# A change to a kernel

A Trainium2 kernel in raw Bass. Each change is traced through the code before it is run; then its result is given, and at the end why.

## The inputs

From the reference program:

~~~python
D_MODEL = 2048
BATCH = 1
SEQ = 256
DEPTH = 2
N_A_LAYERS = DEPTH // 2
N_B_LAYERS = DEPTH - N_A_LAYERS
RMS_EPS = 1e-6
L2_EPS = 1e-6
NEG_INF = -1e30
FORCE_SCORE = 1e4
GDN_QK_HEADS = 16
GDN_V_HEADS = 32
GDN_HEAD_DIM = 128
GDN_QK_DIM = GDN_QK_HEADS * GDN_HEAD_DIM
GDN_V_DIM = GDN_V_HEADS * GDN_HEAD_DIM
GDN_CONV_DIM = 2 * GDN_QK_DIM + GDN_V_DIM
GDN_CONV = 4
GDN_CHUNK = 64
GDN_IN_DIM = GDN_CONV_DIM + GDN_V_DIM + 2 * GDN_V_HEADS
NSA_HEADS = 16
NSA_KV_GROUPS = 4
NSA_HEADS_PER_GROUP = NSA_HEADS // NSA_KV_GROUPS
NSA_HEAD_DIM = 128
NSA_Q_DIM = NSA_HEADS * NSA_HEAD_DIM
NSA_IN_DIM = NSA_Q_DIM + 3 * NSA_HEADS
NSA_KV_DIM = 6 * NSA_KV_GROUPS * NSA_HEAD_DIM
CMP_BLOCK = 32
CMP_STRIDE = 16
CMP_HIDDEN = 256
SEL_BLOCK = 64
SEL_COUNT = 16
WINDOW = 512
Q_BLOCK = 128
SEL_RATIO = SEL_BLOCK // CMP_STRIDE
SEL_OVERLAP_W = (1.0, 2.0, 2.0, 2.0, 1.0)
FFN_HIDDEN = -(-8 * D_MODEL // (3 * 256)) * 256
kernel_name = "yoco_gdn_nsa_hybrid"
~~~

The reference program's inputs, by name, type and shape:

~~~text
x: float32 [1, 256, 2048]
mixer_norm_g: float32 [2, 2048]
ffn_norm_g: float32 [2, 2048]
ffn_w_gate_up: float32 [2, 2048, 11264]
ffn_w_down: float32 [2, 5632, 2048]
gdn_w_in: float32 [1, 2048, 12352]
gdn_conv_w: float32 [1, 4, 8192]
gdn_a_log: float32 [1, 32]
gdn_dt_bias: float32 [1, 32]
gdn_out_norm_g: float32 [1, 128]
gdn_w_out: float32 [1, 4096, 2048]
kv_norm_g: float32 [2048]
kv_w: float32 [2048, 3072]
cmp_pos: float32 [32, 128]
cmp_w1_k: float32 [4096, 256]
cmp_w2_k: float32 [256, 128]
cmp_w1_v: float32 [4096, 256]
cmp_w2_v: float32 [256, 128]
nsa_w_in: float32 [1, 2048, 2096]
nsa_w_out: float32 [1, 2048, 2048]
final_norm_g: float32 [2048]
~~~

## The kernel

This version passes the check below. Parts that the changes do not touch are left out, as marked.

~~~python
import concourse.bass as bass
from concourse import mybir
from contextlib import ExitStack
P = 128
SEQ, DM = 256, 2048
NT = SEQ // P
KT = DM // P
COLS = 512
CHK = 4
CHUNK = CHK * COLS
PIECE = CHUNK // 2
WS = 4
HEADS = 32
GROUPS = 8
FFN_H = 5632
FBLK = FFN_H // COLS
KVG = 4
# ... lines 18 to 20 left out
RAWS = 4
# ... lines 22 to 26 left out
B_FFN0 = C_GDN
B_KV = B_FFN0 + C_FFN
B_CMP = B_KV + C_KV
# ... lines 30 to 41 stand in the diff
O_END = 2 * CHUNKS + 2 * MORE
def surplus(o):
    return MORE * ((o >= O_KV - 8) + (o >= O_END - 8))
# ... lines 45 to 75 left out
    if it not in GDN_PIECES:
# ... lines 77 to 87 left out
    for it in sorted(GDN_PIECES):
# ... lines 89 to 98 left out
    return ACCS.get((it, part, n), 0) if isinstance(it, int) and it in GDN_PIECES else GDN_ACC.get(part, 0)
# ... lines 100 to 253 left out
def att_run(part, g, lo=0, hi=8):
# ... lines 255 to 287 left out
    def __init__(self, start, lists, lo=0, hi=0, body=()):
        self.start, self.lo, self.hi = dict(start), lo, hi
        self.per = {k: sum(q == k for q, _ in body) for k in start}
        self.base, self.index = {}, {}
# ... lines 292 to 305 left out
        pair, at = self.index[key][name]
# ... lines 307 to 328 left out
    for at in range(16):
# ... lines 330 to 344 left out
        for kind in kinds.split():
# ... lines 346 to 365 left out
FFN1 = Phase(NORM4.end, {0: ffn_uses(True, False), 1: ffn_uses(True, True), FBLK - 1: ffn_uses(True, True),
                         FBLK: ffn_uses(False, True)}, 2, FBLK - 1, ffn_uses(True, True))
class Chain:
# ... lines 369 to 374 left out
    def loop(self, lo, hi, per, body):
        base = self.n
# ... lines 377 to 381 left out
def build(nc, stream, consts, params, tails, w2, gfin, x, xt, out):
    f32, f32r = mybir.dt.float32, mybir.dt.float32r
    ALU, ACT, AX = mybir.AluOpType, mybir.ActivationFunctionType, mybir.AxisListType
    MUL, ADD, SUB = ALU.mult, ALU.add, ALU.subtract
# ... lines 386 to 390 left out
    def sb(name, shape, dt=f32):
        return ctx.enter_context(nc.sbuf_tensor(name, shape, dt))
# ... lines 393 to 396 left out
    with ctx:
        RAW = sb("RAW", [P, RAWS, PIECE])
        W_HI, W_LO = (sb(n, [P, WS, PIECE], f32r) for n in ("W_HI", "W_LO"))
        X_HI, X_LO = (sb(n, [P, KT * SEQ], f32r) for n in ("X_HI", "X_LO"))
        A_HI, A_LO, B_HI, B_LO = (sb(n, [P, CHK * SEQ], f32r) for n in ("A_HI", "A_LO", "B_HI", "B_LO"))
        H = sb("H", [P, NT, DM])
        K, PRM = sb("K", [P, K_END]), sb("PRM", [P, A_END])
        GA, GP, CW, SM = sb("GA", [P, GROUPS * GW]), sb("GP", [P, GW]), sb("CW", [P, 32]), sb("SM", [P, 24])
# ... lines 405 to 410 stand in the diff
        def w(off, n):
            return WORK[:, off:off + n]
# ... lines 413 to 428 left out
        def every(at, n=8):
# ... lines 430 to 437 left out
        VN, QK1 = sb("VN", [P, 1024]), sb("QK1", [P, 512])
        vin = [VN[:, u * P:(u + 1) * P] for u in range(8)]
        cq, cv, qkn, vb, E, ES, N, AT, UF, zs = [w(2064 + 1024 * i, 1024) for i in range(10)]
        S, kd = w(2064 + 10240, 512), w(2064 + 10752, 512)
        tailraw = w(7 * 1024, 1024)
        XT = w(2064, KT * SEQ)
# ... lines 444 to 451 stand in the diff
        kT = [w(576, 1024), w(1600, 1024)]
        vS = [w(2624, 1024), w(3648, 1024)]
# ... lines 454 to 456 left out
        BLOCKS = [((TR, UR), (NR, YQ)), ((A_HI, A_LO), (B_HI, B_LO))]
# ... lines 458 to 468 left out
        (in_head, in_const, in_masks, sm_zero, x_first, tail_in, w2_in, fin_in, pad_zero, hi_ready, lo_ready, w_used, x_hi, sumsq, rstd, tail_hi, tail_lo,
# ... lines 470 to 473 left out
         t_done, m1_out, mix, silu_f, hid_done, z_step, z_hi, z_lo, act_lo, cmp_out, h_sum) = (sem(n) for n in (
# ... lines 475 to 482 left out
        raw_full = [sem(f"raw_full{i}") for i in range(RING)]
# ... lines 484 to 490 left out
        def gdn_c(it):
            counts = {n: len(gdn_slots(n)) for n in range(GROUPS + 2)}
            return sum(counts[n] for n in range(it)) if isinstance(it, int) else it * 32 + (counts[0] + counts[1] - 64)
        def gdn_pieces(it):
            slots = gdn_slots(it if isinstance(it, int) else 2)
            return {hs: (*slots[hs], h) for h, hs in enumerate(sorted(slots))}
        def gdn_act(g):
            return (B_HI, B_LO) if isinstance(g, int) and g == GROUPS - 2 else (A_HI, A_LO)
# ... lines 499 to 505 stand in the diff
            if kind == "d" and wrap:
                tile, sem_, n = raw_piece(piece), raw_full[piece % RAWS], 4 * (FBLK - 1) + piece // RAWS + 1
                return tile, sem_, 16 * n + ffn_loads(base)
            s = piece % RING
            tile = RAW[:, s, :] if s < RAWS else raw_more[s - RAWS]
            n = it * 64 + (64 * (wrap - 1) + 16 * (piece // RING + 1))
            return tile, raw_full[s], n + (ffn_loads(base) if s < RAWS else 64 * (FBLK - 1) * (base == B_FFN1))
        def ffn_loads(base):
            return (2 * base + 16) * (16 // RAWS) - (32 * (FBLK - 1) if base == B_FFN1 else 0)
# ... lines 515 to 524 stand in the diff
            return O_ATT + 1 + [p for it in ATT_PIECES for p in it].index(("out", g, 7))
        def raw_piece(h):
            return RAW[:, h % RAWS, :]
        def products(pe, c, h, acc, hi, lo, first, last, base=0):
            pe.wait_ge(lo_ready, c + (h + 1))
            for q in range(2):
                for t in range(NT):
                    dst = ACC[acc][:, t * COLS:(t + 1) * COLS]
                    at = (base + 2 * (h % 2) + q) * SEQ + t * P
                    wh, wl = (b[:, h % WS, q * COLS:(q + 1) * COLS] for b in (W_HI, W_LO))
                    nc.tensor.matmul(dst, hi[:, at:at + P], wh, start=first and h % 2 == 0 and q == 0, stop=False)
                    nc.tensor.matmul(dst, hi[:, at:at + P], wl, start=False, stop=False)
                    m = nc.tensor.matmul(dst, lo[:, at:at + P], wh, start=False, stop=last and h % 2 == 1 and q == 1)
            m.then_inc(w_used, 1)
# ... lines 539 to 554 left out
        def tail_tensor(pe, nth, n):
            wait_past(pe, side_out[0], n)
            pe.wait_ge(tail_lo, nth + 1)
# ... lines 558 to 592 left out
        def gdn_step_tensor(pe, name, p, g, it):
# ... lines 594 to 627 left out
            elif name == "kkqk":
                pe.wait_ge(qkn_done, g + 1)
                qk3 = qkn.rearrange("p (of n) -> p of n", of=2)
                for t in range(NT):
                    for hq in range(2):
                        a, to = hq * SEQ + t * P, (t * 2 + hq) * 2 * P
# ... lines 634 to 697 left out
        def gdn_tensor(pe, it):
            c, pieces = gdn_c(it), gdn_pieces(it)
            first, last = (isinstance(it, int) and it == n for n in (0, GROUPS + 1))
# ... lines 701 to 719 left out
            if last:
                norm_tensor(pe, NORM1, 3, (gdn_acc(it, "out", 7), GDN.after("out3", it)))
        def three(dst, hi, lo, wh, wl, start, stop):
# ... lines 723 to 751 stand in the diff
            first = isinstance(it, int) and it == 0
            final_ = isinstance(it, int) and it == FBLK
            for k in range(8 if first else 0):
                if k % 4 == 0:
                    pe.wait_ge(acc_out[k // 4], ph.before("up" if k else "gate", it))
                if k < 4:
# ... lines 758 to 769 stand in the diff
                    pe.wait_ge(side_out[0], ph.before("hid_t", 0))
                    pe.wait_ge(acc_out[1], ph.after("up", 0))
                    turn(by_block(hid), 0)
            for k in range(0 if first else 4):
                pe.wait_ge(acc_out[k % 2], ph.before(f"down{k}", it))
                if k == 0:
                    pe.wait_ge(act_lo, it + (FBLK if ph is FFN1 else 0))
                if k == (2 if isinstance(it, int) and it == FBLK - 1 else 3) and not final_:
# ... lines 778 to 784 stand in the diff
                norm_tensor(pe, nxt, 3, (1, ph.after("down3", it)))
        def kv_tensor(pe):
            for i, (kind, s, k) in enumerate(KV_CHUNKS):
# ... lines 788 to 809 left out
        def compress_products(pe, kv, i, j):
# ... lines 811 to 813 left out
            for half in range(2):
                h, k = 2 * i + half, 2 * j + half
                pe.wait_ge(lo_ready, O_KV + h + 1)
                for q in range(4):
                    n = (4 * k + q) % 16
                    both = BLOCKS[kv][k // 4][n // 8][:, n % 8 * 120:n % 8 * 120 + P]
                    wh, wl = (b[:, h % WS, q * 256:(q + 1) * 256] for b in (W_HI, W_LO))
# ... lines 821 to 823 left out
                m.then_inc(w_used, 1)
        def hidden_turn(pe):
            pe.wait_ge(cmp_out, 2)
            pe.wait_ge(side_out[0], KV.before("hid_t", 0))
# ... lines 828 to 833 left out
        def second_products(pe):
            pe.wait_ge(side_out[1], KV.before("w2", 0))
            pe.wait_ge(side_out[0], KV.after("hid_t", 0))
# ... lines 837 to 931 left out
                norm_tensor(pe, NORM4, 3, (1, ATTN.after(f"out{KVG - 1}3", it)))
        def split_hi(act, c, h):
# ... lines 934 to 940 stand in the diff
        def take_out(act, p, n, dst, src=None, func=ACT.Copy, **more):
            act.wait_ge(side_full[p], n)
            nc.scalar.activation(dst, SIDE[p][:, :] if src is None else src, func, **more).then_inc(side_out[p], 1)
        def stripe_out(acc, dst, scale, func=ACT.Copy):
# ... lines 945 to 948 left out
        def norm_scalar(act, norm, nth, r, gain):
            act.wait_ge(side_full[r % 2], norm.after(f"norm{r}", 0))
            if norm is NORM3:
                act.wait_ge(w_used, kv_done("kv", 5, r))
            for q in range(4):
                kt = 4 * r + q
# ... lines 955 to 963 left out
        def squares(act, nth, ready, to):
# ... lines 965 to 967 left out
            for t in range(NT):
                if not ready:
                    act.wait_ge(x_in[t], 16)
                if t:
                    act.wait_ge(sumsq, 2 * nth + 1)
                nc.scalar.activation(to[t], H[:, t, :], ACT.Square, accum_out=sumsq_c[:, t:t + 1]).then_inc(sumsq, 1)
        def act_in_scalar(act, p, n, used, gain=1.0, to=None):
            act.wait_ge(w_used, used)
            act.wait_ge(side_full[p], n)
            nc.scalar.activation((to or A_HI)[:, :], SIDE[p][:, :], ACT.Copy, scale=gain).then_inc(act_hi, 1)
        def pairs64(buf):
            return buf[:, :].rearrange("p (k two n) -> p k two n", two=2, n=64)
        def tail_scalar(act, nth, raw):
            act.wait_ge(tail_in, 16 * nth + 16)
# ... lines 982 to 984 left out
        def gdn_step_scalar(act, name, p, g, it, used):
# ... lines 986 to 1004 left out
            elif name in ("qk_t", "v_t"):
                nth, dst = (1, cv) if name == "v_t" else (0, cq)
                wait_past(act, conv_done, g * 4 + 2 * nth)
                wait_past(act, qkn_done, g + nth)
                if nth == 0:
                    nc.scalar.activation(CW[:, :], PRM[:, ds(g * 32 + A_CONV, 32)], ACT.Copy).then_inc(cw_ready, 1)
# ... lines 1011 to 1110 left out
        def gdn_scalar(act, it):
            c, pieces = gdn_c(it), gdn_pieces(it)
            first, last = (isinstance(it, int) and it == n for n in (0, GROUPS + 1))
# ... lines 1114 to 1117 left out
            for hs in range(32):
# ... lines 1119 to 1123 left out
                if part in ("qk", "v", "z") and n == 7:
                    act.wait_ge(w_used, c + (h + 1))
                    if first:
                        act.wait_ge(rstd, 1)
                    if part == "z":
                        wait_past(act, o_scaled, LATE_Z if isinstance(it, int) and it == GROUPS else it)
# ... lines 1130 to 1141 left out
        def stripe_squares(act, ph, k):
            act.wait_ge(acc_out[k % 2], ph.after(f"down{k}", FBLK))
            for t in range(NT):
                nc.scalar.activation(fin_junk[:, (2 * k + t) * COLS:(2 * k + t + 1) * COLS],
# ... lines 1146 to 1156 stand in the diff
                act.wait_ge(full, n)
                if kind == "21":
# ... lines 1159 to 1171 stand in the diff
            first, last, final_ = (isinstance(it, int) and it == n for n in (0, FBLK - 1, FBLK))
            late = FBLK - 1 if ph is FFN1 else 0
            for k in range(8 if first else 0):
                for half in range(2):
# ... lines 1176 to 1178 left out
                    else:
                        ffn_hi(act, ph, base, ob, 1, h + WS - 16)
                if k == 3:
                    act.wait_ge(w_used, c + 8)
                    act.wait_ge(acc_out[1], ph.before("up", it))
                    act.wait_ge(rstd, nrm)
# ... lines 1185 to 1195 stand in the diff
                ffn_hi(act, ph, base, ob, it, e + WS)
                if e == 1 and isinstance(it, int) and it == 1:
                    take_out(act, 0, ph.after("hid_t", 0), hid_t)
                    act.wait_ge(side_out[0], ph.after("hid_t", 0))
                    nc.scalar.activation(A_HI[:, :], hid_t, ACT.Copy).then_inc(act_hi, 1)
            for k in range(0 if first else 4):
# ... lines 1202 to 1205 left out
                if k == (2 if last else 3) and not final_:
                    take_out(act, 0, ph.after("hid_t", it), hid_t)
                    if last:
# ... lines 1209 to 1215 stand in the diff
                        ffn_hi(act, ph, base, ob, it, e + WS)
                if final_ and nxt and k:
                    norm_scalar(act, nxt[0], nxt[1], k - 1, nxt[2])
                if final_ and not nxt and k:
# ... lines 1220 to 1228 left out
            if not final_:
                act.wait_ge(side_out[0], ph.after("hid_t", it))
                nc.scalar.activation(A_HI[:, :], hid_t, ACT.Copy).then_inc(act_hi, 1)
# ... lines 1232 to 1234 left out
            else:
                stripe_squares(act, ph, 3)
                act.wait_ge(rstd, 5)
                for half in range(2):
                    part = hn[:, 1, half * 1024:(half + 1) * 1024]
                    nc.scalar.activation(part, part, ACT.Copy, scale=rstd_c[:, 1:2]).then_inc(y_act, 1)
        def kv_scalar(act):
            act.wait_ge(rstd, 3)
            for i, (kind, s, k) in enumerate(KV_CHUNKS):
# ... lines 1244 to 1247 left out
                if kind == "kv" and k == 3:
                    act.wait_ge(w_used, kv_done(kind, s, k))
# ... lines 1250 to 1254 left out
                for kv in range(2):
                    if (kind, s, k) == HC_OUT[kv]:
                        act.wait_ge(w_used, kv_done("cmp", kv, 3))
                        nc.scalar.activation(hc[0:120, kv * 256:(kv + 1) * 256],
                                             SIDE[1][0:120, kv * COLS:kv * COLS + 256], ACT.Copy).then_inc(cmp_out, 1)
                if (kind, s, k) == HID_AT:
                    take_out(act, 0, KV.after("hid_t", 0), rows64(hcT), rows64(SIDE[0][:, 0:256]), ACT.Silu)
                if (kind, s, k) == W2_AT:
                    act.wait_ge(side_full[1], KV.after("w2", 0))
                    nc.scalar.activation(kcT[:, 0:60], SIDE[1][:, 0:60], ACT.Copy)
                    nc.scalar.activation(vc, SIDE[1][0:CB, COLS:2 * COLS], ACT.Copy).then_inc(side_out[1], 1)
# ... lines 1266 to 1272 left out
        def blocks_hi(act, kv):
            act.wait_ge(w_used, O_KV)
# ... lines 1275 to 1342 left out
        def norm_vector(dve, norm, nth, r, gain):
            dve.wait_ge(x_hi, 4 * nth + r + 1)
            for q in range(4):
                kt = 4 * r + q
# ... lines 1347 to 1351 left out
        def add_to_h(dve, n, acc, stripe):
            dve.wait_ge(w_used, n)
            dst = H[:, :, stripe * COLS:(stripe + 1) * COLS]
            nc.vector.tensor_tensor(dst, dst, tiles2(ACC[acc][:, :]), ADD).then_inc(acc_out[acc], 1)
        def act_in_vector(dve, p, nth, gain=None, to=None):
            dve.wait_ge(act_hi, nth)
            to_hi, to_lo = to or (A_HI, A_LO)
            hi = to_hi[:, :].bitcast(f32)
# ... lines 1360 to 1376 left out
        def conv(link, dst, nth, blocks, taps):
            for tap in taps:
                for b in blocks:
                    wc = CW[:, 16 * nth + 4 * b + tap:16 * nth + 4 * b + tap + 1]
                    d, src = dst[:, b * SEQ:(b + 1) * SEQ], cin[:, b, tap:tap + SEQ]
# ... lines 1382 to 1424 left out
        def gdn_step_vector(dve, link, name, p, g, it):
# ... lines 1426 to 1432 left out
            elif name[:5] == "conv_":
                nth, half, part = name[5:-2] == "v", int(name[-2]), "ab".index(name[-1])
# ... lines 1435 to 1455 left out
            elif name == "kkqk":
# ... lines 1457 to 1459 left out
                for of, buf in ((1, N), (0, AT)):
                    src = pairs[:, :, of, :].unsqueeze(2).broadcast_to([P, 4, 2, P])
# ... lines 1462 to 1504 left out
            elif name == "nw":
# ... lines 1506 to 1508 left out
                nc.vector.tensor_tensor(units(NR[:, :]), units(UF), every(K_ID), ADD).then_inc(side_out[p], 1)
            elif name == "ru":
                dve.wait_ge(side_full[p], n)
                nc.vector.tensor_tensor(UF, UR[:, :].bitcast(f32), side[:, :], ADD).then_inc(side_out[p], 1)
# ... lines 1513 to 1536 left out
        def gdn_vector(dve, link, it):
            c, pieces = gdn_c(it), gdn_pieces(it)
            first, last = (isinstance(it, int) and it == n for n in (0, GROUPS + 1))
            for hs in range(32):
# ... lines 1541 to 1544 left out
                if part in ("out", "old") and n % 2:
                    add_to_h(dve, c + (h + 1), gdn_acc(it, part, n), n // 2)
                    if part == "out" and n > 1 and last:
                        norm_vector(dve, NORM1, 1, n // 2 - 1, 1)
                for name, p, w_ in gdn_steps(it, hs):
                    gdn_step_vector(dve, link, name, p, it - 1 if w_ == SOLVE else it, it)
                if part:
# ... lines 1552 to 1559 stand in the diff
            if kind == "21":
                nc.vector.tensor_tensor(lo[:, 0:COLS], raw[:, COLS:2 * COLS], hi[:, 0:COLS], SUB).then_inc(lo_ready, 1)
            else:
# ... lines 1563 to 1577 stand in the diff
                i = nc.vector.tensor_tensor(tiles2(t13), tiles2(b11_22),
                                            b12_21[:, 0:COLS].unsqueeze(1).broadcast_to([P, 2, COLS]), ADD)
            else:
                dve.wait_ge(t_done, done + n)
                a = (t13 if n == 1 else t24)[:, 0:COLS]
                b = (b11_22 if n == 1 else b12_21)[:, COLS:2 * COLS]
                i = nc.vector.tensor_tensor(t24[:, (n - 1) * COLS:n * COLS], a, b, ADD)
# ... lines 1585 to 1598 stand in the diff
                nc.vector.tensor_tensor(z5, a21, a22, SUB).then_inc(z_step, 1)
                nc.vector.tensor_tensor(z7, a11, a21, SUB)
                dve.wait_ge(z_step, n + 2)
                nc.vector.tensor_tensor(z6, a11, z5, SUB).then_inc(z_step, 1)
# ... lines 1603 to 1612 stand in the diff
            nth = 1 if ph is FFN1 else 0
            late = (FBLK - 1) * nth
            for k in range(8 if first else 0):
                token_sums(dve, ph, norm, nth, k)
                if k == 7:
                    dve.wait_ge(acc_out[0], ph.after("gate", it))
                    dve.wait_ge(w_used, c + 16)
# ... lines 1620 to 1624 left out
                for half in range(2):
                    h = 2 * k + half
                    if h + WS < 16:
# ... lines 1628 to 1648 stand in the diff
                    nc.vector.tensor_tensor(c_add[:, COLS:1024], m5, dif, ADD)
                    dve.wait_ge(mix, it + late)
                    nc.vector.tensor_tensor(c_add[:, 1024 + COLS:2048], m5, c_add[:, 1024:1024 + COLS],
                                            SUB).then_inc(acc_out[1], 1)
# ... lines 1653 to 1659 stand in the diff
                if k == 1 and not final_:
                    for t in range(NT):
                        up = c_sum[:, t * 1024:(t + 1) * 1024].rearrange("p (h two n) -> p h two n", h=2, two=2)[:, :, 1, :]
                        to, by = (b[:, t * COLS:(t + 1) * COLS].rearrange("p (h n) -> p h n", h=2) for b in (hid, sg))
                        dve.wait_ge(silu_f, 2 * it + (2 * late + t - 1))
# ... lines 1665 to 1675 stand in the diff
                        ffn_lo(dve, ph, base, ob, it, e + WS)
                if k == 2 and isinstance(it, int) and it == FBLK - 1:
                    hid_lo(FBLK, B_HI, B_LO)
                if final_ and nxt and k:
# ... lines 1680 to 1700 left out
        def blocks_vector(dve, kv, half):
            src = kvT[kv].rearrange("p (g n r) -> p g n r", g=KVG, r=16)
# ... lines 1703 to 1739 left out
        def att_step_vector(dve, link, name, p, g, it):
            n = ATTN.after(f"{name}{g}", it) if p is not None else None
            b = "ab".find(name[-1])
            if name == "gates_f":
# ... lines 1744 to 1747 left out
                for t in range(NT):
                    for br in range(3):
                        src = gsig[:, t * 48 + br * 16:t * 48 + br * 16 + 16].rearrange("p (g h) -> p g h", h=4)
# ... lines 1751 to 1813 left out
        def rstd_pool(pool, link, nth):
            pool.wait_ge(sumsq, 2 * nth + 2)
# ... lines 1816 to 1831 left out
        def _(sp):
            def load_xt(r):
                cols = slice(4 * r * SEQ, 4 * (r + 1) * SEQ)
                sp.dma_start(XT[:, cols], xt[:, cols]).then_inc(xt_in[r], 16)
            def load_piece(chunk, k):
                at = k % 2 * PIECE
                sp.dma_start(RAW[:, k % RAWS, :], stream[chunk][:, at:at + PIECE]).then_inc(raw_full[k % RAWS], 16)
            sp.dma_start(PRM[:, :], params).then_inc(in_head, 16)
# ... lines 1840 to 1847 left out
            for t in range(NT):
                sp.dma_start(H[:, t, :], x[t * P:(t + 1) * P, :]).then_inc(x_in[t], 16)
            sp.dma_start(K[:, 0:K_EARLY], consts[:, 0:K_EARLY]).then_inc(in_const, 16)
            sp.dma_start(tailraw, tails[:, 0:KT * 64]).then_inc(tail_in, 16)
            for k in range(RAWS):
                sp.wait_ge(lo_ready, k + 1)
                load_piece(2 + k // 2, RAWS + k)
            sp.dma_start(K[:, K_EARLY:], consts[:, K_EARLY:]).then_inc(in_masks, 16)
            def feed(first, end, more=0):
                with sp.Fori(2 * first // RAWS, 2 * end // RAWS) as i:
                    for k in range(RAWS):
                        sp.wait_ge(lo_ready, i * RAWS + (k - RAWS + 1 + more))
                        load_piece(i * (RAWS // 2) + k // 2, k)
            def feed_ffn(base, ob):
                def next_piece(it, p, free):
                    tile, full, _ = raw_at(base, 1, 0, "", p)
                    sp.wait_ge(lo_ready, ffn_c(ob, it) + free)
                    at = p % 2 * PIECE
                    sp.dma_start(tile, stream[it * 12 + (base - 4 + p // 2)][:, at:at + PIECE]).then_inc(full, 16)
                free = [p - RING + 1 for p in range(RING)] + [RAW_FREE[p] + 1 for p in range(24 - RING)]
                for p in range(24):
                    next_piece(1, p, p - RAWS + 1 if p < RAWS else free[p])
                with sp.Fori(2, FBLK) as it:
# ... lines 1871 to 1877 stand in the diff
            feed(B_KV, B_KV + 8, MORE)
            sp.wait_ge(w_used, O_KV)
            sp.wait_ge(sumsq, 6)
            sp.dma_start(w2s, w2).then_inc(w2_in, 16)
            sp.dma_start(tailraw2, tails[:, KT * 64:]).then_inc(tail_in, 16)
            feed(B_KV + 8, B_FFN1 + 8, MORE)
            feed_ffn(B_FFN1, O_FFN1)
            sp.dma_start(gfs, gfin).then_inc(fin_in, 16)
            for half in range(2):
                cols = slice(half * 1024, (half + 1) * 1024)
                sp.wait_ge(y_dve, half + 1)
                sp.dma_start(out[0:P, cols], hn[:, 0, cols]).then_inc(out_done, 16)
                sp.wait_ge(y_act, half + 1)
                sp.dma_start(out[P:SEQ, cols], hn[:, 1, cols]).then_inc(out_done, 16)
            sp.wait_ge(out_done, 16 * 4)
        @block.tensor
        def _(pe):
# ... lines 1895 to 1898 left out
                gdn_tensor(pe, it)
            gdn_tensor(pe, LATE_Z)
# ... lines 1901 to 1907 stand in the diff
            ffn_tensor(pe, FFN0, O_FFN0, NORM1, FBLK - 1, None)
            ffn_tensor(pe, FFN0, O_FFN0, NORM1, FBLK, NORM2)
            kv_tensor(pe)
# ... lines 1911 to 1917 stand in the diff
            ffn_tensor(pe, FFN1, O_FFN1, NORM4, FBLK - 1, None)
            ffn_tensor(pe, FFN1, O_FFN1, NORM4, FBLK, None)
        @block.scalar
        def _(act):
# ... lines 1922 to 1952 left out
        def _(dve):
# ... lines 1954 to 1956 left out
            dve.memset(YQ[:, :].bitcast(f32), 0.0).then_inc(pad_zero, 1)
# ... lines 1958 to 1979 left out
            done = GROUPS + FBLK + KVG
# ... lines 1981 to 1987 left out
        def _(pool):
# ... lines 1989 to 2043 left out
    at = 0
# ... lines 2045 to 2051 left out
    for it in range(GROUPS + 2):
# ... lines 2053 to 2079 left out
    for kind, s, k in KV_CHUNKS:
# ... lines 2081 to 2093 left out
        for nth in range(2):
# ... lines 2095 to 2126 left out
~~~

## The check

Each version is built for the chip and then run in the instruction-level simulator with its race detector on. The run must end, and the outputs must be finite and agree with the reference within bounds. A version can fail by a data race, a semaphore race, a deadlock, NaN or inf, wrong values, a read of memory that it has not written, or a refusal by the build. The simulator fills memory that was never written with NaN and refuses most reads of bytes that still belong to an earlier tile.

## Change 1, to the kernel above

~~~diff
--- before.py
+++ after.py
@@ -30,12 +30,24 @@
 B_ATT = B_CMP + C_CMP
 B_FFN1 = B_ATT + C_ATT
 CHUNKS = B_FFN1 + C_FFN
-FFN_PIECE = {"11": 0, "21": 1, "13": 0, "24": 0, "pa": 2, "pb": 3}
-FFN_ORDER = 4 * ["11 21 13 24 pa pb"]
-FFN_OPS = [(kind, j, 4 * j + FFN_PIECE[kind]) for j in range(4) for kind in FFN_ORDER[j].split()] +     [("d", n, 16 + n) for n in range(8)]
+SEVEN, PLAIN = (0, 1, 2, 4, 5, 6), (3, 7)
+FFN_PAIRS = range(8)
+FFN_PIECE = {"11": 0, "21": 1, "13": 0, "24": 0, "pa": 0, "pb": 1}
+FFN_OPS = [(kind, q, 2 * q + FFN_PIECE[kind]) for q in FFN_PAIRS
+           for kind in ("11 21 13 24" if q in SEVEN else "pa pb").split()] + [("d", n, 16 + n) for n in range(8)]
 FFN_AT = {op[:2]: e for e, op in enumerate(FFN_OPS)}
-RAW_FREE = [FFN_AT[kind, j] for j in range(4) for kind in ("11", "21", "pa", "pb")] + [24 + n for n in range(8)]
-MORE = 8 * (FBLK - 1)
+UPS, PER = len(FFN_OPS) - 8, len(FFN_OPS)
+PRODUCTS = {"11": (("m1", "a11", 0), ("c12", "z3", 1)), "21": (("c11", "a12", 0),),
+            "13": (("m5", "z5", 0), ("m7", "z7", 1)), "24": (("m6", "z6", 0), ("c21", "a22", 1)),
+            "pa": (("c11", "a11", 0), ("c21", "a21", 0), ("c12", "a12", 1), ("c22", "a22", 1)),
+            "pb": (("c12", "a11", 0), ("c22", "a21", 0), ("c11", "a12", 1), ("c21", "a22", 1))}
+UP_SUMS = [(e, i, to[0]) for e in range(UPS) for i, to in enumerate(PRODUCTS[FFN_OPS[e][0]])]
+SUM_FIRST = {to: (e, i) for e, i, to in reversed(UP_SUMS)}
+SUM_LAST = {to: (e, i) for e, i, to in UP_SUMS}
+SUM_LAG = {q: 1 if q - 1 in SEVEN else 0 for q in SEVEN}
+RAW_FREE = [FFN_AT[kind, q] + SUM_LAG.get(q, 0) for q in FFN_PAIRS
+            for kind in (("11", "21") if q in SEVEN else ("pa", "pb"))] + [UPS + n for n in range(8)]
+MORE = (PER - 24) * (FBLK - 1)
 RING = 6
 O_FFN0 = 2 * B_FFN0
 O_KV, O_CMP, O_ATT, O_FFN1 = [2 * b + MORE for b in (B_KV, B_CMP, B_ATT, B_FFN1)]
@@ -405,6 +417,7 @@
         GS = sb("GS", [P, 8])
         TR, UR, NR, YQ, YB = (sb(n, [P, 1024], f32r) for n in ("TR", "UR", "NR", "YQ", "YB"))
         UQ, UB, NQ = sb("UQ", [P, 256], f32r), sb("UB", [P, 512], f32r), sb("NQ", [P, 256])
+        ZX = sb("ZX", [P, 512], f32r)
         WORK = sb("WORK", [P, 13 * 1024 + 384])
         ACC = [psum(f"ACC{i}") for i in range(2)]
         SIDE = [psum(f"SIDE{i}") for i in range(2)]
@@ -444,8 +457,8 @@
         junk = w(8 * 1024, DM)
         sg, hid = w(0, 1024), w(1024, 1024)
         t13, t24, c_add, dif, c_sum = w(4096, 1024), w(5120, 1024), w(8192, 2048), w(7168, 512), w(10240, 2048)
-        hid_t, z_sum, x_sum = w(12288, 1024), w(6144, 2048), w(10240, 2048)
-        Z_HI, Z_LO = (TR, UR), (NR, YQ)
+        hid_t, z_sum, x_sum = w(12288, 1024), w(6144, 3072), w(9216, 3072)
+        Z_HI, Z_LO = (TR, UR, YB[:, 0:512], YB[:, 512:1024]), (NR, YQ, UB, ZX)
         h_part = [b[:, k * 1024:(k + 1) * 1024] for b in (c_add, c_sum) for k in range(2)]
         raw_more = [w(2048, 1024), w(3072, 1024)]
         kcT, vc = w(0, 64), WORK[0:CB, 64:576]
@@ -499,7 +512,7 @@
         def gdn_done(eng, name, it):
             eng.wait_ge(side_out[GDN_PAIR[name]], GDN.after(name, it))
         def ffn_c(ob, it):
-            return {0: ob, FBLK: ob + 32 * FBLK - 40}[it] if isinstance(it, int) and it in (0, FBLK) else it * 32 + (ob - 16)
+            return {0: ob, FBLK: ob + 16 + PER * (FBLK - 1) - UPS}[it] if isinstance(it, int) and it in (0, FBLK) else it * PER + (ob + 16 - PER)
         def ffn_raw(base, it):
             return it * 24 + (2 * base - 8)
         def raw_at(base, it, wrap, kind, piece):
@@ -515,10 +528,10 @@
         def kv_done(*chunk):
             return O_KV + 2 * KV_AT[chunk] + 2
         def ffn_ahead(it, e):
-            if e < 32:
+            if e < PER:
                 return FFN_OPS[e], 0
             last = isinstance(it, int) and it == FBLK - 1
-            return (("d", e - 32, e - 32) if last else FFN_OPS[e - 32]), 1
+            return (("d", e - PER, e - PER) if last else FFN_OPS[e - PER]), 1
         def att_act(g):
             return (TR, UR) if g % 2 else (A_HI, A_LO)
         def att_last(g):
@@ -723,29 +736,23 @@
             nc.tensor.matmul(dst, hi, wh, start=start, stop=False)
             nc.tensor.matmul(dst, hi, wl, start=False, stop=False)
             return nc.tensor.matmul(dst, lo, wh, start=False, stop=stop)
+        def z_at(i, n):
+            if n < 4:
+                return tuple(b[i // 2][:, i % 2 * COLS + n * P:i % 2 * COLS + (n + 1) * P] for b in (Z_HI, Z_LO))
+            return tuple(b[2 + i // 2][:, i % 2 * 256 + (n - 4) * P:i % 2 * 256 + (n - 3) * P] for b in (Z_HI, Z_LO))
         def up_products(pe, c, e):
-            kind, j, _ = FFN_OPS[e]
+            kind, q, _ = FFN_OPS[e]
             pe.wait_ge(lo_ready, c + (e + 1))
-            m1, m6, m7, m5 = (ACC[i][:, k * COLS:(k + 1) * COLS] for i in range(2) for k in range(2))
-            c11, c12, c21, c22 = (SIDE[1 - i][:, k * COLS:(k + 1) * COLS] for i in range(2) for k in range(2))
-            kt = 4 * j + (2 if kind[0] == "p" else 0)
-            a11, a21, a12, a22 = (tuple(b[:, at:at + P] for b in (X_HI, X_LO))
-                                  for at in ((kt + q) * SEQ + t * P for q in range(2) for t in range(NT)))
-            z5, z7, z6, z3 = (tuple(b[i][:, k * COLS + j * P:k * COLS + (j + 1) * P] for b in (Z_HI, Z_LO))
-                              for i in range(2) for k in range(2))
-            f, l = j == 0, j == 3
-            early = f and FFN_AT["pa", 0] < FFN_AT["24", 0]
-            todo = {"11": [(m1, a11, 0, f, l), (c12, z3, 1, f, False)],
-                    "21": [(c11, a12, 0, f, False)],
-                    "13": [(m5, z5, 0, f, l), (m7, z7, 1, f, l)],
-                    "24": [(m6, z6, 0, f, l), (c21, a22, 1, f and not early, False)],
-                    "pa": [(c11, a11, 0, False, False), (c21, a21, 0, early, False), (c12, a12, 1, False, False),
-                           (c22, a22, 1, f, False)],
-                    "pb": [(c12, a11, 0, False, l), (c22, a21, 0, False, l), (c11, a12, 1, False, l),
-                           (c21, a22, 1, False, l)]}[kind]
-            for dst, (hi, lo), half, start, stop in todo:
+            to = {n: ACC[i][:, k * COLS:(k + 1) * COLS] for n, i, k in (("m1", 0, 0), ("m6", 0, 1), ("m7", 1, 0), ("m5", 1, 1))}
+            to |= {f"c{2 - i}{k + 1}": SIDE[i][:, k * COLS:(k + 1) * COLS] for i in range(2) for k in range(2)}
+            by = {f"a{t + 1}{k + 1}": tuple(b[:, (2 * q + k) * SEQ + t * P:(2 * q + k) * SEQ + (t + 1) * P] for b in (X_HI, X_LO))
+                  for t in range(NT) for k in range(2)}
+            if q in SEVEN:
+                n = SEVEN.index(q)
+                by |= {name: z_at(i, n) for i, name in enumerate(("z5", "z7", "z6", "z3"))}
+            for i, (dst, left, half) in enumerate(PRODUCTS[kind]):
                 wh, wl = (b[:, e % WS, half * COLS:(half + 1) * COLS] for b in (W_HI, W_LO))
-                m = three(dst, hi, lo, wh, wl, start, stop)
+                m = three(to[dst], *by[left], wh, wl, (e, i) == SUM_FIRST[dst], (e, i) == SUM_LAST[dst])
             m.then_inc(w_used, 1)
         def ffn_tensor(pe, ph, ob, norm, it, nxt):
             c = ffn_c(ob, it)
@@ -758,12 +765,12 @@
                     pe.wait_ge(side_out[k % 2], norm.after(f"norm{k}", 0))
                 for half in range(2):
                     products(pe, c, 2 * k + half, k // 4, X_HI, X_LO, k % 4 == 0, k % 4 == 3, 4 * (k % 4))
-            for e in range(0 if first or final_ else 24):
+            for e in range(0 if first or final_ else UPS):
                 if e == 0:
                     pe.wait_ge(acc_out[0], ph.before("m16", it))
-                if e == FFN_AT["24", 0] or FFN_OPS[e][0] == "pa" and e < FFN_AT["24", 0]:
+                if e == SUM_FIRST["c21"][0]:
                     pe.wait_ge(side_out[0], ph.before("hid_t", it))
-                if e == FFN_AT["13", 0]:
+                if e == SUM_FIRST["m5"][0]:
                     pe.wait_ge(acc_out[1], ph.before("m57", it))
                 up_products(pe, c, e)
                 if e == 1 and isinstance(it, int) and it == 1:
@@ -778,7 +785,7 @@
                     pe.wait_ge(hid_done, it + (FBLK - 1 if ph is FFN1 else 0))
                     turn(by_block(hid), 0)
                 for half in range(2):
-                    products(pe, c, 24 + 2 * k + half, k % 2, *((B_HI, B_LO) if final_ else (A_HI, A_LO)), True, True)
+                    products(pe, c, UPS + 2 * k + half, k % 2, *((B_HI, B_LO) if final_ else (A_HI, A_LO)), True, True)
                 if final_ and nxt and k:
                     norm_tensor(pe, nxt, k - 1, ((k - 1) % 2, ph.after(f"down{k - 1}", it)))
             if final_ and nxt:
@@ -934,7 +941,7 @@
             if isinstance(c, int) and c + h >= O_END:
                 return
             more = surplus(c + h) if isinstance(c, int) else 0
-            act.wait_ge(raw_full[h % RAWS], (c - 2 * more if more else c) * (16 // RAWS) + 16 * (h // RAWS + 1))
+            act.wait_ge(raw_full[h % RAWS], (c - more - more // MORE * 8 * (FBLK - 1) if more else c) * (16 // RAWS) + 16 * (h // RAWS + 1))
             if not (isinstance(c, int) and c + h < WS):
                 act.wait_ge(w_used, c + (h + 1 - WS))
             nc.scalar.activation(W_HI[:, h % WS, :], raw_piece(h), ACT.Copy).then_inc(hi_ready, 1)
@@ -1146,11 +1153,11 @@
                                      H[:, t, k * COLS:(k + 1) * COLS], ACT.Square,
                                      accum_out=fin_parts[:, 4 * t + k:4 * t + k + 1]).then_inc(sumsq, 1)
         def ffn_hi(act, ph, base, ob, it, e):
-            (kind, j, piece), wrap = ffn_ahead(it, e)
+            (kind, q, piece), wrap = ffn_ahead(it, e)
             act.wait_ge(w_used, ffn_c(ob, it) + (e + 1 - WS))
             dst = W_HI[:, e % WS, :]
             if kind in ("13", "24"):
-                act.wait_ge(t_done, sums_done(ph, it, wrap) + (3 * j + (1 if kind == "13" else 3)))
+                act.wait_ge(t_done, sums_done(ph, it, wrap) + (3 * SEVEN.index(q) + (1 if kind == "13" else 3)))
                 src = t13 if kind == "13" else t24
             else:
                 src, full, n = raw_at(base, it, wrap, kind, piece)
@@ -1159,13 +1166,14 @@
                     dst, src = dst[:, 0:COLS], src[:, COLS:2 * COLS]
             nc.scalar.activation(dst, src, ACT.Copy).then_inc(hi_ready, 1)
         def sums_done(ph, it, wrap):
-            return it * 12 + (12 * (wrap - 1) + (12 * (FBLK - 1) if ph is FFN1 else 0))
+            n = 3 * len(SEVEN)
+            return it * n + (n * (wrap - 1) + (n * (FBLK - 1) if ph is FFN1 else 0))
         def gate_out(act, buf, t):
             nc.scalar.activation(sg[:, t * COLS:(t + 1) * COLS].rearrange("p (h n) -> p h n", h=2),
                                  buf.rearrange("p (h two n) -> p h two n", h=2, two=2)[:, :, 0, :], ACT.Silu,
                                  scale=rstd_c[:, t:t + 1]).then_inc(silu_f, 1)
         def down_out(act, c, k):
-            act.wait_ge(w_used, c + (26 + 2 * k))
+            act.wait_ge(w_used, c + (UPS + 2 + 2 * k))
             nc.scalar.activation(h_part[k], ACC[k % 2][:, :], ACT.Copy).then_inc(acc_out[k % 2], 1)
         def ffn_scalar(act, ph, base, ob, it, nrm, nxt):
             c = ffn_c(ob, it)
@@ -1185,11 +1193,12 @@
                     stripe_out(0, sg, rstd_c, ACT.Silu)
                 if k == 4:
                     act.wait_ge(z_step, 4 * (ph is FFN1) + 4)
-                    for i in range(2):
-                        nc.scalar.activation(Z_HI[i][:, :], z_sum[:, i * 1024:(i + 1) * 1024], ACT.Copy).then_inc(z_hi, 1)
-            for e in range(0 if first or final_ else 24):
-                if e == 20:
-                    act.wait_ge(w_used, c + 19)
+                    for i in range(4):
+                        to, src = z_part(Z_HI, i)
+                        nc.scalar.activation(to, src, ACT.Copy).then_inc(z_hi, 1)
+            for e in range(0 if first or final_ else UPS):
+                if e == UPS - 4:
+                    act.wait_ge(w_used, c + SUM_LAST["m1"][0] + 1)
                     if not (isinstance(it, int) and it == 1):
                         act.wait_ge(h_sum, 64 * it + 64 * (late - 1))
                     nc.scalar.activation(c_add[:, 0:COLS], ACC[0][:, 0:COLS], ACT.Copy).then_inc(m1_out, 1)
@@ -1209,7 +1218,7 @@
                         act.wait_ge(side_out[0], ph.after("hid_t", it))
                         nc.scalar.activation(B_HI[:, :], hid_t, ACT.Copy).then_inc(act_hi, 1)
                 for half in range(2):
-                    e = 24 + 2 * k + half
+                    e = UPS + 2 * k + half
                     if final_:
                         split_hi(act, c, e + WS)
                     else:
@@ -1552,8 +1561,12 @@
                     split_lo(dve, c, h + WS)
             if last:
                 norm_vector(dve, NORM1, 1, 3, 1)
+        def z_part(z, i):
+            src = z_sum.rearrange("p (i n) -> p i n", i=4)
+            src = src[:, i % 2 * 2:i % 2 * 2 + 2]
+            return z[i][:, :].rearrange("p (i n) -> p i n", i=2), src[:, :, 0:COLS] if i < 2 else src[:, :, COLS:768]
         def ffn_lo(dve, ph, base, ob, it, e):
-            (kind, j, piece), wrap = ffn_ahead(it, e)
+            (kind, q, piece), wrap = ffn_ahead(it, e)
             dve.wait_ge(hi_ready, ffn_c(ob, it) + (e + 1))
             hi, lo = W_HI[:, e % WS, :].bitcast(f32), W_LO[:, e % WS, :]
             raw = raw_at(base, it, wrap, kind, piece)[0]
@@ -1563,15 +1576,16 @@
                 src = {"13": t13, "24": t24}.get(kind, raw)
                 nc.vector.tensor_tensor(lo, src, hi, SUB).then_inc(lo_ready, 1)
             for n in range(3):
-                weight_sum(dve, ph, base, ob, it, e + 2 - n, n)
-        def weight_sum(dve, ph, base, ob, it, e, n):
-            (kind, j, piece), wrap = ffn_ahead(it, e)
-            if kind != "11":
+                for lag in range(2):
+                    weight_sum(dve, ph, base, ob, it, e + 2 - n - lag, n, lag)
+        def weight_sum(dve, ph, base, ob, it, e, n, lag):
+            (kind, q, piece), wrap = ffn_ahead(it, e)
+            if kind != "11" or SUM_LAG[q] != lag:
                 return
             b11_22, b12_21 = (raw_at(base, it, wrap, kind, p)[0] for p in (piece, piece + 1))
-            done = sums_done(ph, it, wrap) + 3 * j
+            done = sums_done(ph, it, wrap) + 3 * SEVEN.index(q)
             if n < 2:
-                dve.wait_ge(lo_ready, ffn_c(ob, it) + (e - 3 + n))
+                dve.wait_ge(lo_ready, ffn_c(ob, it) + (e - 3 + 2 * lag + n))
             if n == 0:
                 for p in (piece, piece + 1):
                     dve.wait_ge(*raw_at(base, it, wrap, kind, p)[1:])
@@ -1585,14 +1599,14 @@
             i.then_inc(t_done, 1)
         def token_sums(dve, ph, norm, nth, k):
             n = 4 * nth
-            x4 = x_sum.rearrange("p (j a n) -> p a j n", j=4, a=4)
+            x4 = x_sum.rearrange("p (j a n) -> p a j n", j=6, a=4)
             a11, a21, a12, a22 = (x4[:, i] for i in range(4))
-            z5, z7, z6, z3 = (z_sum[:, i * COLS:(i + 1) * COLS].rearrange("p (j n) -> p j n", j=4) for i in range(4))
+            z5, z7, z6, z3 = (z_sum[:, i * 768:(i + 1) * 768].rearrange("p (j n) -> p j n", j=6) for i in range(4))
             if k == 2:
                 for r in range(2):
                     dve.wait_ge(side_out[r], norm.after(f"norm{2 + r}", 0))
-                hi, lo = (b[:, :].rearrange("p (j a n) -> p j a n", j=4, a=2)[:, :, 0, :] for b in (X_HI, X_LO))
-                nc.vector.tensor_tensor(x_sum.rearrange("p (j n) -> p j n", j=4), hi.bitcast(f32), lo.bitcast(f32),
+                hi, lo = (b[:, :].rearrange("p (j n) -> p j n", j=2)[:, :, 0:1536] for b in (X_HI, X_LO))
+                nc.vector.tensor_tensor(x_sum.rearrange("p (j n) -> p j n", j=2), hi.bitcast(f32), lo.bitcast(f32),
                                         ADD).then_inc(z_step, 1)
             elif k == 3:
                 dve.wait_ge(z_step, n + 1)
@@ -1603,10 +1617,10 @@
                 dve.wait_ge(z_step, n + 3)
                 nc.vector.tensor_tensor(z3, a12, z6, SUB).then_inc(z_step, 1)
             elif k == 4:
-                for i in range(2):
-                    dve.wait_ge(z_hi, 2 * nth + i + 1)
-                    nc.vector.tensor_tensor(Z_LO[i][:, :], z_sum[:, i * 1024:(i + 1) * 1024],
-                                            Z_HI[i][:, :].bitcast(f32), SUB).then_inc(z_lo, 1)
+                for i in range(4):
+                    dve.wait_ge(z_hi, n + i + 1)
+                    to, src = z_part(Z_LO, i)
+                    nc.vector.tensor_tensor(to, src, z_part(Z_HI, i)[0].bitcast(f32), SUB).then_inc(z_lo, 1)
         def ffn_vector(dve, ph, base, ob, norm, it, hi0, nxt, link=None):
             c = ffn_c(ob, it)
             first, final_ = (isinstance(it, int) and it == n for n in (0, FBLK))
@@ -1628,21 +1642,21 @@
                         split_lo(dve, c, h + WS)
                         for n in range(2):
                             if h + WS + 2 - n == 16:
-                                weight_sum(dve, ph, base, ob, 1, 0, n)
+                                weight_sum(dve, ph, base, ob, 1, 0, n, 0)
                     else:
                         ffn_lo(dve, ph, base, ob, 1, h + WS - 16)
             def hid_lo(n, hi, lo):
                 dve.wait_ge(act_hi, n + hi0)
                 nc.vector.tensor_tensor(lo[:, :], hid_t, hi[:, :].bitcast(f32), SUB).then_inc(act_lo, 1)
-            for e in range(0 if first or final_ else 24):
-                if e == 20:
+            for e in range(0 if first or final_ else UPS):
+                if e == UPS - 4:
                     hid_lo(it, A_HI, A_LO)
-                if e == 22:
-                    dve.wait_ge(w_used, c + 22)
+                if e == UPS - 2:
+                    dve.wait_ge(w_used, c + UPS - 2)
                     dve.wait_ge(m1_out, it + late)
                     nc.vector.tensor_tensor(dif, ACC[0][:, COLS:2 * COLS], c_add[:, 0:COLS], SUB).then_inc(acc_out[0], 1)
                 ffn_lo(dve, ph, base, ob, it, e + WS)
-                if e == 22:
+                if e == UPS - 2:
                     m7, m5 = ACC[1][:, 0:COLS], ACC[1][:, COLS:2 * COLS]
                     dve.wait_ge(acc_out[0], ph.after("m16", it))
                     nc.vector.tensor_tensor(c_add[:, 1024:1024 + COLS], m7, dif, SUB).then_inc(mix, 1)
@@ -1653,7 +1667,7 @@
             for k in range(0 if first else 4):
                 if k == 0 and not final_:
                     dve.wait_ge(acc_out[1], ph.after("m57", it))
-                    dve.wait_ge(w_used, c + 24)
+                    dve.wait_ge(w_used, c + UPS)
                     for t in range(NT):
                         at = slice(t * 1024, (t + 1) * 1024)
                         nc.vector.tensor_tensor(c_sum[:, at], SIDE[1 - t][:, :], c_add[:, at], ADD).then_inc(c_out[t], 1)
@@ -1665,11 +1679,11 @@
                         i = nc.vector.scalar_tensor_tensor(to, up, rstd_c[:, t:t + 1], by, MUL, MUL)
                     i.then_inc(hid_done, 1)
                 for half in range(2):
-                    e = 24 + 2 * k + half
+                    e = UPS + 2 * k + half
                     if half == 1 and final_:
                         if k == 0:
                             dve.wait_ge(h_sum, 64 * (late + FBLK - 1))
-                        add_to_h(dve, c + (26 + 2 * k), k % 2, k)
+                        add_to_h(dve, c + (UPS + 2 + 2 * k), k % 2, k)
                     if final_:
                         split_lo(dve, c, e + WS)
                     else:
@@ -1871,7 +1885,7 @@
                     for p in range(24):
                         next_piece(it, p, free[p])
                 for p in range(8):
-                    sp.wait_ge(lo_ready, ffn_c(ob, FBLK) + 24 + (free[p] if p < RAWS else p - RAWS + 1))
+                    sp.wait_ge(lo_ready, ffn_c(ob, FBLK) + UPS + (free[p] if p < RAWS else p - RAWS + 1))
                     load_piece(base + C_FFN - 4 + p // 2, p)
             feed(RAWS, B_FFN0 + 8)
             feed_ffn(B_FFN0, O_FFN0)
@@ -1901,7 +1915,7 @@
             gdn_tensor(pe, GROUPS)
             gdn_tensor(pe, GROUPS + 1)
             ffn_tensor(pe, FFN0, O_FFN0, NORM1, 0, None)
-            pe.wait_ge(z_lo, 2)
+            pe.wait_ge(z_lo, 4)
             ffn_tensor(pe, FFN0, O_FFN0, NORM1, 1, None)
             with pe.Fori(2, FBLK - 1) as it:
                 ffn_tensor(pe, FFN0, O_FFN0, NORM1, it, None)
@@ -1911,7 +1925,7 @@
             for it in range(KVG + 2):
                 att_tensor(pe, it)
             ffn_tensor(pe, FFN1, O_FFN1, NORM4, 0, None)
-            pe.wait_ge(z_lo, 4)
+            pe.wait_ge(z_lo, 8)
             ffn_tensor(pe, FFN1, O_FFN1, NORM4, 1, None)
             with pe.Fori(2, FBLK - 1) as it:
                 ffn_tensor(pe, FFN1, O_FFN1, NORM4, it, None)
~~~

### Trace

1. Hunks in order.
   - Module tables: six SEVEN pairs with four ops each, two PLAIN pairs with two; UPS = 28, PER = 36, MORE = 12·10 = 120. New SUM_FIRST, SUM_LAST, SUM_LAG and RAW_FREE.
   - New tile ZX [P,512] f32r. `z_sum` covers WORK 6144–9216 and `x_sum` 9216–12288. Z_HI/Z_LO gain YB halves, UB and ZX.
   - ffn_c and ffn_ahead use PER.
   - up_products and ffn_tensor are table-driven, touching ACC and SIDE.
   - split_hi's raw_full count; ffn_hi, sums_done (t_done) and down_out.
   - z_hi/z_lo in four parts; weight_sum with a lag; token_sums with j=6.
   - ffn_vector indices; the SP tail wait; PE waits `z_lo` 4 and 8.

2. Op numbering. The pairs start at e = 0, 4, 8, 12 (pa, pb), 14, 18, 22, 26 (pa, pb); d is 28–35. Every e%WS slot carries over because 36 is a multiple of 4. `ffn_c` gives it=1 → ob+16 and it=10 → ob+340. For it=11 it gives ob+348, so the d ops start at ob+376 = (ob+340)+36. Total ops are 16+360+8 = 384, against 264 pieces, a difference of 120 = MORE. The O_ constants agree.

3. Does split_hi still count loads? Each FFN puts 80 pieces on slots 4 and 5 and adds 120 ops. At FFN0's final h=32, c+32 = ob+380, and minus 120 and 80 this is ob+180, so slot 0 needs ob/4+46 loads. Actual: ob/4 + 4 + 40 + 2 = ob/4+46. At FFN1's final, `more` = 240 and `more // MORE * 8 * (FBLK - 1)` = 160. The result B/2+26 equals (2B−80)/4+46, so the count is exact.

4. Do the products match the weights? SEVEN needs piece 0 = [b11|b22] and piece 1 = [b12|b21]. `pa` uses a11 and a21 with half 0, a12 and a22 with half 1, hence [b11|b22]. `pb` is [b12|b21]. Both forms read one layout, so pairs may change form without repacking. The packing lines are left out and the diff does not touch them. The product lists are those removed, with SIDE[1] still c11/c12 and SIDE[0] c21/c22.

5. PSUM starts and stops. Each destination is 512 fp32, one bank. First writes: m1 and c12 at e=0, c11 at 1, m5 and m7 at 2, m6 and c21 at 3, c22 at 12. Last writes: m1 22, m5 and m7 24, m6 25, every c at 27. One start per bank fits the Trainium skill's PSUM rule that a first matmul clears its whole bank. The waits land at `SUM_FIRST["c21"][0]` = 3 and `SUM_FIRST["m5"][0]` = 2, and c22 follows the SIDE[0] wait.

6. Are the evacuations early? ACT reads m1 after w_used c+23, so op 22 is done; PE then touches other banks. DVE reads m6 after c+26 (op 25 done), and m7/m5 after that. SIDE is read after c+28. At e=26 DVE has already issued lo through 29, so PE can reach op 25 and no cycle forms.

7. Lagged sums. SUM_LAG is 0 for q=0 and 4, 1 for q=1, 2, 5 and 6. For "11" at E, sum n runs in ffn_lo(E−2+n+lag). With q=1 (E=4) they run at lo 3, 4 and 5. The n=0 wait is `e - 3 + 2 * lag + n` = 3, so op 2 ("13" of q0) has finished with t13. The n=1 wait is 4, so op 3 has finished with t24. For q=4 (E=14, lag 0) the waits are 11 and 12, covering ops 10 and 11. Each wait counts lo ops already issued, so DVE cannot block itself. ACT's hi for "13" at E+2 and "24" at E+3 come after n=0 at E−1 and n=2 at E+1.

8. Do the boundary trips call each sum once? In the prologue, q0's n=0 and n=1 come at h=10 and 11 through the explicit call, and n=2 in ffn_lo(0). Index −1 selects a "d" and returns. In a middle trip, ffn_lo(39) runs q1's n=0 for e=40, and the next trip's ffn_lo(4) runs n=1. On it=10, ffn_ahead yields "d", so none is made. t_done is 18 per trip; FFN1 adds 180. These agree.

9. Are raw slots reloaded too soon? Of the sums, the last to read b11_22 is n=1 in ffn_lo(E−1+lag), the last to read b12_21 is n=2 in ffn_lo(E+lag). RAW_FREE names lo ops E+lag and E+1+lag, each later on DVE. RAW_FREE runs 0,1,5,6,9,10,12,13,14,15,19,20,23,24,26,27, then 28 onward, monotonic for the in-order SP. q5's pieces 10 and 11 need lo count 11 and are wanted at ffn_lo(17); d piece 18 needs 24 and is wanted at op 30. The loader does not starve DVE. The final tail uses ffn_c(FBLK)+UPS+free, the old relation.

10. Z indexing. X columns run (k,t,n) per pair, 512 each; two runs of 1536 are pairs 0–2 and 4–6, matching SEVEN.index. z_sum has four blocks of 768. z_part copies 0:512 into TR/UR and 512:768 into 256-wide quarters of YB. z_at reads i%2·512+n·128 for n<4 and i%2·256+(n−4)·128 otherwise, the same places. Z_LO's UB and ZX are 512 wide and fully written before `pe.wait_ge(z_lo, 4)`. Counts are 4 per phase: z_hi n+i+1, z_lo 4 then 8.

11. Does the enlarged z_sum/x_sum hit live data? It now also covers 8192–10240, which junk, N, AT and c_add use. DVE writes x_sum at k=2, after `norm.after(f"norm{2 + r}", 0)` on both side_out. It has also passed split_lo for h+WS up to 7, behind hi ops ACT issues after the previous phase's squares. ScalarE is strict FIFO by the Trainium skill's TensorE page, so the junk writes precede. split_lo's own wait is in left-out lines. In the other direction, ACT first writes c_add at it=1 after w_used c+23, behind PE's z_lo wait, which follows DVE's last z_sum read. hid_t starts at 12288 where x_sum ends; t13/t24 end at 6144. No overlap is live.

12. YB and UB were solve buffers. Z_HI writes follow z_step 4, behind the norm transposes, which follow every earlier PE read in program order. Other users are in left-out lines; apart from the reads through Z_HI and Z_LO, nothing printed reads YB or UB during an FFN.

13. Space and legality. ZX adds 2 KiB; K_END, A_END and GW are left out, so the total cannot be formed. New operands are 3-D SBUF patterns with partition first, and matmul slices 128 wide. The `three(to[dst], *by[left], …)` arguments match its signature.

14. Weighing: no printed line gives a fault. The riskiest new access is the lagged sum reading raw pieces and rewriting t13/t24, closed by `dve.wait_ge(lo_ready, ffn_c(ob, it) + (e - 3 + 2 * lag + n))` and by `FFN_AT[kind, q] + SUM_LAG.get(q, 0)`. Remaining doubts are the SBUF total and unseen users of YB and UB. The forecast is a pass.

Verdict before the run: it passes the check (chance of passing: 82 in 100).

### Result

The version passed the check.

## Why change 1 passed

A near version failed with a data race:

~~~text
RaceCondition: Single-core race (core 0)
READ(RAW) without proper synchronization with prior op WRITE(RAW) that updates raw_full0 to 1760, but this READ only waited on raw_full0 >= 1744. The prior op is SDMA packets on HWDGE queue of SP (qSPDynamicHW) engines 0,1,2,3,4,5,6,7,8,9,10,11,12,13,14,15 (#526 on engine 0).
Prior Instruction I-401 :  SP DMACopy wait:S[lo_ready]>=633 out=[dt.float32@RAW_set:[[4096, 128], [1, 1024]]] in=[dt.float32@stream_set+67633152:[[2048, 128], [1, 1024]]] queue=qSPDynamicHW mode=Copy oob_is_err=True cce_op=AluOpType.bypass single_packet=False ant_dge_precooked=True  update:S[raw_full0]+=16
[cut]
~~~

From that version to this one:

~~~diff
--- before.py
+++ after.py
@@ -942,5 +942,5 @@
                 return
             more = surplus(c + h) if isinstance(c, int) else 0
-            act.wait_ge(raw_full[h % RAWS], (c - 2 * more if more else c) * (16 // RAWS) + 16 * (h // RAWS + 1))
+            act.wait_ge(raw_full[h % RAWS], (c - more - more // MORE * 8 * (FBLK - 1) if more else c) * (16 // RAWS) + 16 * (h // RAWS + 1))
             if not (isinstance(c, int) and c + h < WS):
                 act.wait_ge(w_used, c + (h + 1 - WS))
~~~

The riskiest place is the load count in `split_hi`. Ops and loads used to differ by 80 per FFN, and slots 4 and 5 take another 80 pieces, so `2 * more` happened to remove both. With `MORE` = 120 it would remove 240 where 120 + 80 = 200 is due. The line that holds is `c - more - more // MORE * 8 * (FBLK - 1)`.

The message fits FFN0's final trip. Its wait `lo_ready` >= 633 equals (256 + 348) + 28 + 1, that is `ob` = 256 and p = 4, loaded on slot 0. ACT reads that piece at h = 32 with c = 604.

- The kept line asks for (604 − 200)·4 + 16·9 = 1760, exactly the load's update.
- The near version asks for (604 − 240)·4 + 144 = 1600, which adds no order.
- The reported 1744 matches the earlier wait for "d" piece 0: 16·41 + 1088.

So the near version's ACT could read RAW before the DMA landed. The rule comes from the message and from the Trainium skill's DMA page: data has landed only when the full increment has arrived. The three-step sums, which the kernel had before and of which some now lag by one op, are kept in order by `(e - 3 + 2 * lag + n)` and `SUM_LAG.get(q, 0)`.

The trace in hindsight. The forecast was right. Step 3 decided it: its ob/4 + 46 loads is 64 + 46 = 110 at `ob` = 256, and 110·16 = 1760, the message's value. It also checked FFN1, B/2 + 26. Steps 7 to 9 closed the lagged sums with real numbers, and recounting confirms them. Steps 11 and 12 rested partly on left-out lines (split_lo's wait, other users of YB and UB), and step 13 could not form the SBUF total. The pass settles the space doubt for the build and the buffer doubts for the simulated run; a run on the chip is not run.

To carry over. When a change alters how many ops run per loaded piece, recompute every semaphore threshold derived from the op count, at the final trip of each phase. Look for a factor such as `2 * more` that was right only because two counts were equal.
